# A change to a kernel

A Trainium2 kernel in Tile for eight cores. Each change is traced through the code before it is run; then its result is given, and at the end why.

## The inputs

From the reference program:

~~~python
D_MODEL = 2048
BATCH = 1
SEQ = 512
DEPTH = 1
N_META = 16
CONV_K = 4
GDN_HEADS = 8
GDN_DK = 128
GDN_DV = 128
GDN_CHUNK = 64
GLA_HEADS = 4
GLA_DK = 128
GLA_DV = 256
GLA_CHUNK = 16
GLA_GATE_RANK = 16
GLA_GATE_NORMALIZER = 16.0
GDN_QK = GDN_HEADS * GDN_DK
GDN_V = GDN_HEADS * GDN_DV
GLA_QK = GLA_HEADS * GLA_DK
GLA_V = GLA_HEADS * GLA_DV
MIX_WIDTH = GDN_V + GLA_V
D_FF = -(-8 * D_MODEL // (3 * 256)) * 256
IN_SPLITS = (2 * GDN_QK + GDN_V, GDN_V, GDN_HEADS, GDN_HEADS, GLA_QK, GLA_QK, GLA_V, GLA_V, GLA_GATE_RANK)
D_IN = sum(IN_SPLITS)
IN_OFFSETS = tuple(int(i) for i in np.cumsum(IN_SPLITS)[:-1])
NORM_EPS = 1e-6
kernel_name = "hybrid_gdn_gla_meta_block"
_first_inputs = setup_float32
_narrow_inputs = setup_float32
~~~

The reference program's inputs, by name, type and shape, before any split over the cores:

~~~text
x: bfloat16 [1, 512, 2048]
meta_tokens: bfloat16 [16, 2048]
attn_norm_w: bfloat16 [1, 2048]
w_in: bfloat16 [1, 2048, 7200]
gdn_conv_w: bfloat16 [1, 4, 3072]
gdn_a_log: bfloat16 [1, 8]
gdn_dt_bias: bfloat16 [1, 8]
gdn_norm_w: bfloat16 [1, 128]
gla_gate_w2: bfloat16 [1, 16, 512]
gla_gate_b: bfloat16 [1, 512]
gla_norm_w: bfloat16 [1, 256]
w_out: bfloat16 [1, 2048, 2048]
ffn_norm_w: bfloat16 [1, 2048]
w_gate: bfloat16 [1, 2048, 5632]
w_up: bfloat16 [1, 2048, 5632]
w_down: bfloat16 [1, 5632, 2048]
final_norm_w: bfloat16 [2048]
~~~

## The kernel

This version passes the check below. Parts that the changes do not touch are left out, as marked.

~~~python
from concourse import mybir
import concourse.bass as bass
F32, BF, U16 = mybir.dt.float32, mybir.dt.bfloat16, mybir.dt.uint16
ALU = mybir.AluOpType
AF = mybir.ActivationFunctionType
ALL = ("core_a", "core_b", "hbm")
QUAD = ("core_a", "core_b")
GROUPS = [list(range(8))]
def input_shard_spec():
    return {
        "gdn_a_log": (None, ALL),
        "gdn_dt_bias": (None, ALL),
        "gla_gate_w2": (None, None, QUAD),
        "gla_gate_b": (None, QUAD),
        "ffn_norm_w": (None, ALL),
        "final_norm_w": (ALL,),
        "w_out": (None, None, ALL),
        "w_gate": (None, None, ALL),
        "w_up": (None, None, ALL),
        "w_down": (None, None, ALL),
    }
def kernel(tc, ins, outs):
    nc = tc.nc
    V, A, P, T = nc.vector, nc.scalar, nc.gpsimd, nc.tensor
    EPS = 1e-6
# ... lines 26 to 28 left out
    HALF = [(0, 272), (272, 256)]
    CH = [[0, 1, 2], [3, 4]]
    import contextlib
    es = contextlib.ExitStack()
    with es:
# ... lines 34 to 39 left out
        def sb(shape, dt, name, tag=None):
            return cst.tile(shape, dt, name=name, tag=tag or name)
        TWO = set("gX osq vn0 vn1 Tm0 TTm0 Tm1 TTm1".split())
        CM = set("xr sc se ss ft1 ft2".split())
        ALIAS = {"ot1": "gkd", "l2ln": "gab", "gs1": "gab", "silu01": "silu00", "silu11": "silu10", "gE2": "gng", "l2sq": "ss", "l2ex": "ss"}
# ... lines 45 to 48 left out
        def tmp(shape, dt, tag, bufs=None):
            tg = ALIAS.get(tag, tag)
            if tg in CM:
                return cm.tile(shape, dt, name=tag, tag=tg, bufs=2)
            return wk.tile(shape, dt, name=tag, tag=tg, bufs=bufs or (2 if tg in TWO else 1))
        def pt(shape, tag, dt=F32):
            return ps.tile(shape, dt, name=tag, tag=tag, bufs=2)
        def pj(shape, dt=F32):
            return pt(shape, "pj", dt)
        def pl(shape, dt=F32):
            return pt(shape, "pl", dt)
        act = A.activation
        def rsqrt(dst, src, scale, ln, post=None):
            act(ln, src, AF.Ln, scale=scale, bias=eps_t[0 : src.shape[0]])
            if post is None:
                act(dst, ln, AF.Exp, scale=-0.5)
            else:
                act(dst, ln, AF.Exp, scale=-0.5, bias=post)
        def sigmoid(x, n):
            c = tmp([128, n], BF, "sc")
            V.tensor_scalar_max(c[:], x, -40.0)
            e = tmp([128, n], F32, "se")
            act(e[:], c[:], AF.Exp, scale=-1.0)
            act(e[:], e[:], AF.Ln, bias=1.0)
            s = tmp([128, n], BF, "ss")
            act(s[:], e[:], AF.Exp, scale=-1.0)
            return s
        x_all = sb([128, 16 * 640], BF, "x_all", "xs")
        x_sb = [x_all[:, 2048 * t : 2048 * t + 2048] for t in range(4)]
        xm = sb([128, 2048], BF, "xm", "w_gr")
# ... lines 79 to 86 left out
        S = nc.sync
        S.dma_start(out=rowsA[:], in_=ins["attn_norm_w"][0].rearrange("(k p) -> k p", p=128))
        S.dma_start(out=x_sb[0][:], in_=xin[:, 0])
        for i in range(3):
            A.dma_start(out=rows[4 * i : 4 + 4 * i], in_=ins["gdn_conv_w"][0, :, bass.ds(pid * 128 + 1024 * i, 128)])
        S.dma_start(out=xm[112:128], in_=ins["meta_tokens"][:, :])
        S.dma_start(out=x_sb[1][:], in_=xin[:, 1])
        A.dma_start(out=rows[12:13], in_=ins["gdn_norm_w"][:, :])
        A.dma_start(out=rows[13:15], in_=ins["gla_norm_w"][0].rearrange("(k p) -> k p", p=128))
        A.dma_start(out=rows[15:17], in_=ins["ffn_norm_w"][0].rearrange("(k p) -> k p", p=128))
        A.preload_act_table_set("natural_log_exp_and_others")
        def load_w(name, off, width=128):
            t = sb([128, 16, width], BF, name)
            S.dma_start(out=t[:], in_=w_in[:, :, off])
            return t
        w_k = load_w("w_k", bass.ds(pid * 128 + 1024, 128))
        S.dma_start(out=w_s[:, :, 0:16], in_=w_in[:, :, 7184:7200])
        S.dma_start(out=w_s[:, :, 16:32], in_=w_in[:, :, 4096:4112])
        S.dma_start(out=sc2[:, 0:1], in_=ins["gdn_a_log"][0:1, 0:1].broadcast_to([128, 1]))
        S.dma_start(out=sc2[:, 1:2], in_=ins["gdn_dt_bias"][0:1, 0:1].broadcast_to([128, 1]))
        S.dma_start(out=x_sb[2][:], in_=xin[:, 2])
        S.dma_start(out=x_sb[3][:], in_=xin[:, 3])
        w_q = load_w("w_q", bass.ds(pid * 128, 128))
        w_v = load_w("w_v", bass.ds(pid * 128 + 2048, 128))
        S.dma_start(out=w2[0:16], in_=ins["gla_gate_w2"][0])
        S.dma_start(out=w2[16:17], in_=ins["gla_gate_b"][:, :])
# ... lines 113 to 115 left out
        w_z = load_w("w_z", bass.ds(pid * 128 + 3072, 128))
        w_gr = load_w("w_gr", bass.ds(lh * 256 + 6160, 256), 256)
        x_own = sb([128, 4, 256], BF, "x_own")
        S.dma_start(out=x_own[:], in_=xin[:, :, bass.ds(pid * 256, 256)])
        fw = sb([128, 256], BF, "fw")
        S.dma_start(out=fw[:], in_=ins["final_norm_w"][:].unsqueeze(0).broadcast_to([128, 256]))
        w_o = sb([128, 16, 256], BF, "w_o")
        S.dma_start(out=w_o[:], in_=ins["w_out"][0].rearrange("(k p) c -> p k c", p=128))
# ... lines 124 to 127 left out
        def load_gate_up():
            t = sb([128, 16, 640], BF, "w_u", "xs")
            for k in range(4):
                S.dma_start(out=w_g[k][:], in_=gsrc[:, 4 * k : 4 * k + 4, 0:640])
                S.dma_start(out=t[:, 4 * k : 4 * k + 4], in_=usrc[:, 4 * k : 4 * k + 4, 0:640])
            return t
        def load_wgu():
            t = sb([128, 16, 2, 64], BF, "w_gu", "junk")
            S.dma_start(out=t[:, :, 0], in_=gsrc[:, :, 640:704])
            S.dma_start(out=t[:, :, 1], in_=usrc[:, :, 640:704])
            return t
        def load_wd(after):
            src = ins["w_down"][0].rearrange("(r q) c -> q r c", r=8)
            for k in range(6):
                t = sb([128, 8, 256], BF, f"w_d{k}", ("w_q", "w_k", "w_v", "w_z", "w_gk", "w_gq")[k])
                kp = 128 if k < 5 else 64
                if k == 5:
                    V.memset(t[64:128], 0.0)
                ld = S.dma_start(out=t[0:kp], in_=src[128 * k : 128 * k + kp])
                tc.add_manual_dep(ld.ins, after.name, mybir.DependencyInfo(mybir.DependencyClass.Sync, mybir.DependencyReason.DATA), reason="keep the exchange's DMA path free")
                w_d.append(t)
        ones_b = sb([128, 128], BF, "ones_b")
        V.memset(ones_b[:], 1.0)
        ident = sb([128, 128], BF, "ident")
        def sel(out, in_, op, base, cm, pattern):
            P.affine_select(out=out, in_=in_, pattern=pattern, compare_op=op, fill=0.0, base=base, channel_multiplier=cm)
        sel(ident[:], ones_b[:], ALU.is_equal, 0, 1, [[-1, 128]])
        U_b = sb([128, 128], BF, "U_b")
        SL_b = sb([128, 128], BF, "SL_b")
        SU_b = sb([128, 128], BF, "SU_b")
        Mc = sb([128, 9, 128], BF, "Mc")
        vmask = sb([128, 3], F32, "vmask")
        LEV = (64, 32, 16, 8, 4, 2, 1)
        bd = {1: ident, 128: ones_b}
        ML, MU = {}, {}
        def late_consts():
            sel(U_b[:], ones_b[:], ALU.is_ge, 0, -1, [[1, 128]])
            sel(SL_b[:], ones_b[:], ALU.is_gt, 0, 1, [[-1, 128]])
            P.tensor_sub(SU_b[:], U_b[:], ident[:])
            for s_ in (2, 4, 8, 16, 32, 64):
                t = sb([128, 128], BF, f"bd{s_}")
                v = t[:].rearrange("p (b s) -> p b s", s=s_)
                o = ones_b[:].rearrange("p (b s) -> p b s", s=s_)
                nb = 128 // s_
                sel(v, o, ALU.is_ge, 0, 1, [[-s_, nb], [0, s_]])
                sel(v, v, ALU.is_ge, s_ - 1, -1, [[s_, nb], [0, s_]])
                bd[s_] = t
            for h in (1, 2, 4, 8, 16, 32, 64):
                d = sb([128, 128], BF, f"dd{h}", "ddt" if h < 8 else None)
                P.tensor_sub(d[:], bd[2 * h][:], bd[h][:])
                u = sb([128, 128], BF, f"mu{h}")
# ... lines 179 to 181 left out
            for l, h in enumerate(LEV):
                mv = Mc[:, l].rearrange("p (b t h) -> p b t h", t=2, h=h)
                sl = SL_b[:].rearrange("p (b t h) -> p b t h", t=2, h=h)
                ub = U_b[:].rearrange("p (b t h) -> p b t h", t=2, h=h)
                bh = bd[h][:].rearrange("p (b t h) -> p b t h", t=2, h=h)
                for t, src in ((0, sl), (1, ub)):
                    P.tensor_mul(mv[:, :, t], src[:, :, t], bh[:, :, t])
            P.tensor_copy(Mc[:, 7], U_b[:])
            P.tensor_copy(Mc[:, 8], SL_b[:])
            P.memset(vmask[:], 1.0)
            sel(vmask[:, 0:1], vmask[:, 0:1], ALU.is_gt, 16, -1, [[0, 1]])
        eps_t = sb([128, 1], F32, "eps_t")
        V.memset(eps_t[:], EPS)
        lq_t = sb([128, 1], F32, "lq_t")
        import math
        V.memset(lq_t[:], -0.5 * math.log(128.0))
        wz = sb([128, 512], BF, "wz", "raw0")
        V.memset(wz[:], 0.0)
        pw_ = ps.tile([128, 512], F32, name="warm", tag="g1", bufs=2)
        for _ in range(12):
            T.matmul(pw_[:], lhsT=wz[:, 0:128], rhs=wz[:], start=True, stop=True)
        pr = pl([128, 16], BF)
        T.transpose(pr[:], rowsA[:], ident[0:16, 0:16])
        vecA = sb([128, 16], F32, "vecA")
        V.tensor_copy(vecA[:], pr[:])
        vec = sb([128, 17], F32, "vec")
        diag = sb([128, 12, 128], BF, "diag")
        def row_consts():
            pr = pl([128, 17], BF)
            T.transpose(pr[:], rows[:], ident[0:17, 0:17])
            V.tensor_copy(vec[:], pr[:])
            for i in (4, 5, 6, 7, 0, 1, 2, 3, 8, 9, 10, 11):
                if i < 4:
                    act(diag[:, i], ident[:], AF.Copy, scale=vec[:, i : i + 1])
                else:
                    V.tensor_scalar_mul(diag[:, i], ident[:], vec[:, i : i + 1])
        nea = sb([128, 1], F32, "nea")
        dtb = sb([128, 1], F32, "dtb")
        ssq = sb([128, 5], F32, "ssq")
        rst = sb([128, 5], F32, "rst")
        rst0 = sb([16, 1], F32, "rst0")
        rb = sb([128, 528], F32, "rb")
        V.memset(ssq[:], 1.0)
        def stats(t):
            src = xm if t == 0 else x_sb[t - 1]
            n = 128
            if t != 1:
                junk = sb([128, 2048], BF, "junk")
                act(junk[0:n], src[:], AF.Square, accum_out=ssq[0:n, t : t + 1])
            else:
                junk = sb([128, 2048], BF, f"junkv{t}", "G2_1" if t < 3 else "xm")
                V.scalar_tensor_tensor(out=junk[0:n], in0=src[:], scalar=1.0, in1=src[:], op0=ALU.mult, op1=ALU.mult, accum_out=ssq[0:n, t : t + 1])
        xT = sb([128, 16, 528], BF, "xT")
        lns = sb([128, 8], F32, "lns")
        def hilo(src, nm):
            n = src.shape[1]
            t = cst.tile([128, 2, n], BF, name=nm, tag=nm)
            V.tensor_copy(t[:, 0], src)
            V.tensor_sub(t[:, 1], src, t[:, 0])
            return t
        def bcast_cols(dst, src, sels, ptile, nm):
            hl = hilo(src, nm)
            p = ptile([128, sum(x.shape[1] for x in sels)])
            o = 0
            for c, x in enumerate(sels):
                n = x.shape[1]
                for t in range(2):
                    T.matmul(p[:, o : o + n], lhsT=hl[:, t, c : c + 1].broadcast_to([128, 128]), rhs=x, start=(t == 0), stop=(t == 1))
                o += n
            A.copy(dst, p[:])
            return hl
        def prep(h):
            c0, n = HALF[h]
            for kt in range(16):
                p = (pl if h or kt % 2 else pj)([128, 384], BF)
                blocks = [xm, x_sb[0], x_sb[1]] if h == 0 else [x_sb[2], x_sb[3]]
                for t, b in enumerate(blocks):
                    T.transpose(p[:, 128 * t : 128 * t + 128], b[:, kt * 128 : kt * 128 + 128], ident[:])
                o = 112 if h == 0 else 0
                if kt % 2:
                    act(xT[:, kt, c0 : c0 + n], p[:, o : o + n], AF.Copy, scale=vecA[:, kt : kt + 1])
                else:
                    V.tensor_scalar_mul(xT[:, kt, c0 : c0 + n], p[:, o : o + n], vecA[:, kt : kt + 1])
            cs = CH[h]
            for t in cs:
# ... lines 267 to 269 left out
            if h == 0:
                hl = bcast_cols(rb[:, 0:272], rst[:, 0:3], [ident[:, 112:128], ident[:], ident[:]], pl, "rhl0")
                p = pl([16, 1])
                for t in range(2):
                    T.matmul(p[:], lhsT=ident[:, 112:128], rhs=hl[:, t, 0:1], start=(t == 0), stop=(t == 1))
                V.tensor_copy(rst0[:], p[:])
            else:
                bcast_cols(rb[:, 272:528], rst[:, 3:5], [ident[:], ident[:]], pl, "rhl1")
        raw = [sb([128, 531], BF, f"raw{i}") for i in range(3)]
        for r_ in raw:
            V.memset(r_[:, 0:3], 0.0)
        gq = sb([128, 272], BF, "gq")
        gk = sb([128, 272], BF, "gk")
        zs = sb([128, 512], BF, "zs")
        rs_ = sb([128, 2, 256], BF, "rs_")
        sT = sb([128, 5, 32], F32, "sT")
# ... lines 286 to 295 left out
        MAINC = [(16, 256), (272, 256)]
        def proj(w, c0, n):
            p = pj([128, n])
            for kt in range(16):
                T.matmul(p[:], lhsT=w[:, kt], rhs=xT[:, kt, c0 : c0 + n], start=(kt == 0), stop=(kt == 15))
            return p
        def padded(t, h):
            if h == 0:
                return [((0, 16), t[:, 0:16]), ((16, 272), t[:, 128:384])]
            return [((0, 256), t[:, 384:640])]
        def proj_small(h):
            chs = CH[h]
            p = pj([128, len(chs), 32])
            for i, c in enumerate(chs):
                m, cs = (16, 0) if c == 0 else (128, 16 + 128 * (c - 1))
                for kt in range(16):
                    T.matmul(p[0:m, i], lhsT=xT[:, kt, cs : cs + m], rhs=w_s[:, kt], start=(kt == 0), stop=(kt == 15))
            o = 1 - h
            if h == 0:
                V.tensor_scalar_mul(sT[0:16, 0], p[0:16, 0], rst0[:])
            c = chs[o]
            V.tensor_mul(sT[:, c : c + 2], p[:, o : o + 2], rst[:, c : c + 2].unsqueeze(2).broadcast_to([128, 2, 32]))
        def low_rank():
            V.tensor_copy(lrs[:, 0], sT[:, 0, 0:16])
            V.tensor_copy(lrs[:, 1:3], sT[:, bass.ds(1 + 2 * hf, 2), 0:16])
            p = pl([16, 3, 128], BF)
            for c in range(3):
                T.transpose(p[:, c], lrs[:, c], ident[:])
            V.tensor_copy(lrT[0:16], p[:].rearrange("p a b -> p (a b)"))
        silu = {}
        def proj_conv(i, h):
            c0, n = HALF[h]
            w = (w_q, w_k, w_v)[i]
            p = proj(w, c0, n)
            V.tensor_mul(raw[i][:, 3 + c0 : 3 + c0 + n], p[:], rb[:, c0 : c0 + n])
            yield
            pc = pt([128, n], "pl" if h and i != 1 else "g1")
            for k in range(4):
                T.matmul(pc[:], lhsT=diag[:, 4 * i + k], rhs=raw[i][:, c0 + k : c0 + k + n], start=(k == 0), stop=(k == 3))
            sg = sigmoid(pc[:], n)
            if i == 2:
                for (a, b), dst in padded(vT, h):
                    V.tensor_mul(dst, sg[:, a:b], pc[:, a:b])
            else:
                s = tmp([128, n], BF, f"silu{i}{h}")
                V.tensor_mul(s[:], sg[:], pc[:])
                silu[i, h] = s
        def l2norm(i, h):
            c0, n = HALF[h]
            dstt = (qT, kT)[i]
            s = silu[i, h]
            sq = tmp([128, n], BF, "l2sq")
            V.tensor_mul(sq[:], s[:], s[:])
            pn = pt([128, n], "pl" if h and i != 1 else "g1")
            T.matmul(pn[:], lhsT=ones_b[:], rhs=sq[:], start=True, stop=True)
            ln = tmp([128, n], F32, "l2ln")
            ex = tmp([128, n], BF, "l2ex")
            rsqrt(ex[:], pn[:], 1.0, ln[:], lq_t[:] if i == 0 else None)
            for (a, b), dst in padded(dstt, h):
                V.tensor_mul(dst, s[:, a:b], ex[:, a:b])
        rbG = sb([128, 272], F32, "rbG")
        rstG = sb([128, 2], F32, "rstG")
        def own_tokens():
            t = sb([128, 16, 272], BF, "xG", "G2_1")
            for a in range(4):
                V.tensor_copy(t[:, 4 * a : 4 * a + 4, 16:272], xT[:, 4 * a : 4 * a + 4, bass.ds(hf * 256 + 16, 256)])
            V.tensor_copy(t[:, :, 0:16], xT[:, :, 0:16])
            V.tensor_copy(rbG[:, 0:16], rb[:, 0:16])
            V.tensor_copy(rbG[:, 16:272], rb[:, bass.ds(hf * 256 + 16, 256)])
            V.tensor_copy(rstG[:], rst[:, bass.ds(hf * 2 + 1, 2)])
            return t
        def projG(w, c0):
            p = pj([128, 272 - c0])
            for kt in range(16):
                T.matmul(p[:], lhsT=w(kt), rhs=xG[:, kt, c0:272], start=(kt == 0), stop=(kt == 15))
            return p
        def proj_gk():
            p = projG(lambda kt: w_gk[:, kt], 0)
            V.tensor_mul(gk[:], p[:], rbG[:])
        def proj_gq():
            p = projG(lambda kt: w_gq[:, kt], 16)
            V.scalar_tensor_tensor(out=gq[:, 16:272], in0=p[:], scalar=128.0**-0.5, in1=rbG[:, 16:272], op0=ALU.mult, op1=ALU.mult)
        vmT = sb([128, 2, 16], BF, "vmT")
        def proj_gv():
            p = pj([128, 2, 16])
            for d in range(2):
                for kt in range(16):
                    T.matmul(p[:, d], lhsT=w_gv[:, kt, 128 * d : 128 * d + 128], rhs=xG[:, kt, 0:16], start=(kt == 0), stop=(kt == 15))
            V.tensor_mul(vmT[:], p[:], rbG[:, 0:16].unsqueeze(1).broadcast_to([128, 2, 16]))
            p = pl([16, 2, 128], BF)
            for d in range(2):
                T.transpose(p[:, d], vmT[:, d], ident[:])
            A.copy(v_gla[0:16, 0], p[:].rearrange("p a b -> p (a b)"))
            for c in (1, 2):
                m = 128
                cs = 16 + 128 * (c - 1)
                p = pj([m, 256])
                for kt in range(16):
                    T.matmul(p[:], lhsT=xG[:, kt, cs : cs + m], rhs=w_gv[:, kt], start=(kt == 0), stop=(kt == 15))
                act(v_gla[0:m, c], p[:], AF.Copy, scale=rstG[:, c - 1 : c])
        def gate(p, rbs, dst, col, after=None):
            x = tmp([128, 256], BF, "xr")
            V.tensor_mul(x[:], p[:], rbs)
            sg = sigmoid(x[:], 256)
            with tc.issue_after(after) if after else contextlib.nullcontext():
                V.scalar_tensor_tensor(out=dst, in0=sg[:], scalar=vec[:, col : col + 1], in1=x[:], op0=ALU.mult, op1=ALU.mult)
        def proj_z(h, after=None):
            m0, mn = MAINC[h]
            gate(proj(w_z, m0, mn), rb[:, m0 : m0 + mn], zs[:, 256 * h : 256 * h + 256], 12, after)
        def proj_gr(d, after=None):
            if True:
                gate(projG(lambda kt: w_gr[:, kt, 128 * d : 128 * d + 128], 16), rbG[:, 16:272], rs_[:, d], 13 + d, after)
        S_f = sb([128, 128], F32, "S_f")
        S_b = sb([128, 128], BF, "S_b")
        V.memset(S_f[:], 0.0)
        V.memset(S_b[:], 0.0)
        SG_f = sb([128, 256], F32, "SG_f")
        SG_m = sb([128, 256], F32, "SG_m")
        SG_b = sb([128, 2, 256], BF, "SG_b")
        SG_x = sb([128, 256], BF, "SG_x")
        flags = sb([128, 4, 2], F32, "flags")
        V.memset(flags[:, :, 0:1], 0.0)
        V.memset(flags[:, :, 1:2], 1.0)
        hfv = sb([128, 2], F32, "hfv")
        V.tensor_copy(hfv[:, 0:1], flags[:, 0, bass.ds(hf, 1)])
        V.tensor_copy(hfv[:, 1:2], flags[:, 0, bass.ds(1 - hf, 1)])
        mx = [sb([128, 256], BF, f"mx{h}") for h in range(2)]
        mxg = sb([128, 2, 256], BF, "mxg")
        def c3(t, n):
            return t.unsqueeze(1).broadcast_to([128, n, 128])
        st = [None, None]
        def gdn_intra(h):
            def at(shape, dt=F32):
                return pt(shape, f"g{h}", dt)
            def tm(shape, dt, tag):
                return tmp(shape, dt, tag + str(h))
            chs = CH[h]
            n = len(chs)
            main = [i for i, c in enumerate(chs) if c > 0]
            sm = tm([128, 8, n], F32, "sm")
            y, m_, sp, g, beta, nbeta = (sm[:, j] for j in range(6))
            vm = vmask[:, 0:n] if h == 0 else vmask[:, 1:3]
            ab = tm([128, n, 2], F32, "absel")
            V.tensor_copy(ab[:, :, 0:1], sT[:, chs[0] : chs[0] + n, bass.ds(pid + 16, 1)])
            V.tensor_copy(ab[:, :, 1:2], sT[:, chs[0] : chs[0] + n, bass.ds(pid + 24, 1)])
            V.tensor_scalar_add(y, ab[:, :, 0], dtb[:])
            V.scalar_tensor_tensor(out=m_, in0=y, scalar=-1.0, in1=y, op0=ALU.mult, op1=ALU.min)
            act(sp, m_, AF.Exp)
            act(sp, sp, AF.Ln, bias=1.0)
            V.scalar_tensor_tensor(out=sp, in0=y, scalar=0.0, in1=sp, op0=ALU.max, op1=ALU.add)
            V.scalar_tensor_tensor(out=g, in0=sp, scalar=nea[:], in1=vm, op0=ALU.mult, op1=ALU.mult)
            act(beta, ab[:, :, 1], AF.Exp, scale=-1.0)
            V.tensor_scalar_add(beta, beta, 1.0)
            V.reciprocal(beta, beta)
            V.tensor_mul(beta, beta, vm)
            V.tensor_scalar_mul(nbeta, beta, -1.0)
            ghl = tm([128, 2, n], BF, "ghl")
            glo = tm([128, n], F32, "glo")
# ... lines 454 to 461 left out
            def gsum(out, lhsT):
                for t in range(2):
                    T.matmul(out.rearrange("p a b -> p (a b)"), lhsT=lhsT, rhs=Gu[:, t].rearrange("p a b -> p (a b)"), start=(t == 0), stop=(t == 1))
# ... lines 465 to 468 left out
            D, DT = tm([128, n, 128], BF, "D"), tm([128, n, 128], BF, "DT")
# ... lines 470 to 473 left out
            pc = at([128, 3, n])
            for j, m in enumerate((U_b, SL_b, ones_b)):
                for t in range(2):
                    T.matmul(pc[:, j], lhsT=m[:], rhs=ghl[:, t], start=(t == 0), stop=(t == 1))
# ... lines 478 to 481 left out
            pg = pl([128, n, 128])
            gsum(pg[:], ones_b[:])
            eg = tm([128, n, 128], BF, "eg")
            act(eg[:], pg[:], AF.Exp)
            qkv_t = {}
            def qkv():
# ... lines 488 to 491 left out
                for i, c in enumerate(chs):
                    T.transpose(pk[:, i], kT[:, 128 * c : 128 * c + 128], ident[:])
                kbg, kd, vb = (tm([128, n, 128], BF, nm) for nm in ("kbg", "kd", "vb"))
                for i in range(n):
# ... lines 496 to 498 left out
                for i, c in enumerate(chs):
                    T.transpose(pv[:, i], vT[:, 128 * c : 128 * c + 128], ident[:])
                for i in range(n):
                    act(vb[:, i], pv[:, i], AF.Copy, scale=beta[:, i : i + 1])
                pqk = pl([128, n, 128])
                for i, c in enumerate(chs):
                    T.matmul(pqk[:, i], lhsT=kT[:, 128 * c : 128 * c + 128], rhs=qT[:, 128 * c : 128 * c + 128], start=True, stop=True)
                QKT = tm([128, n, 128], BF, "QKT")
                V.tensor_mul(QKT[:], pqk[:], DT[:])
                qkv_t.update(qd=qd, kbg=kbg, kd=kd, vb=vb, QKT=QKT)
            if h:
                yield
            pkk = at([128, n, 128])
            for i, c in enumerate(chs):
                kc = kT[:, 128 * c : 128 * c + 128]
                T.matmul(pkk[:, i], lhsT=kc, rhs=kc, start=True, stop=True)
            N = tm([128, n, 128], BF, "N")
            for i in range(n):
                V.scalar_tensor_tensor(out=N[:, i], in0=pkk[:, i], scalar=nbeta[:, i : i + 1], in1=D[:, i], op0=ALU.mult, op1=ALU.mult)
            pnt = at([128, n, 128], BF)
            for i in range(n):
                T.transpose(pnt[:, i], N[:, i], ident[:])
            NT = tm([128, n, 128], BF, "NT")
            A.copy(NT[:], pnt[:])
            B8 = c3(bd[8][:], n)
            P1, P1T = (tm([128, n, 128], BF, nm) for nm in ("P1", "P1T"))
            V.tensor_mul(P1[:], N[:], B8)
            V.tensor_mul(P1T[:], NT[:], B8)
            def mm2(pairs):
                p = at([128, n, 128])
                for i in range(n):
                    for j, (l, r) in enumerate(pairs):
                        T.matmul(p[:, i], lhsT=ident[:] if l is ident else l[:, i], rhs=ident[:] if r is ident else r[:, i], start=(j == 0), stop=(j == len(pairs) - 1))
                return p
            def step_pow(Pm, PmT, nm):
                a, b = mm2([(PmT, Pm)]), mm2([(Pm, PmT)])
                Q, QT = tm([128, n, 128], BF, nm), tm([128, n, 128], BF, nm + "T")
                A.copy(Q[:], a[:])
                V.tensor_copy(QT[:], b[:])
                return Q, QT
            def step_x(X, XT, Pm, PmT, nm):
                a, b = mm2([(ident, X), (PmT, X)]), mm2([(Pm, XT)])
                Q, QT = tm([128, n, 128], BF, nm), tm([128, n, 128], BF, nm + "T")
                A.copy(Q[:], a[:])
                V.tensor_add(QT[:], b[:], XT[:])
                return Q, QT
            if h:
                yield
            else:
                qkv()
            P2, P2T = step_pow(P1, P1T, "P2")
            a, b = mm2([(ident, ident), (ident, P1), (ident, P2), (P1T, P2)]), mm2([(ident, ident), (ident, P1T), (ident, P2T), (P1, P2T)])
            X2, X2T = tm([128, n, 128], BF, "X2"), tm([128, n, 128], BF, "X2T")
            A.copy(X2[:], a[:])
            V.tensor_copy(X2T[:], b[:])
            P4, P4T = step_pow(P2, P2T, "P4")
            Tm, TT = step_x(X2, X2T, P4, P4T, "X")
            for s_ in (8, 16, 32, 64):
                if s_ == 8 and h:
                    yield
                    qkv()
                py = mm2([(NT, Tm)])
                Y = tm([128, n, 128], BF, "Y")
                V.tensor_mul(Y[:], py[:], c3(ML[s_][:], n))
                b, T0 = mm2([(Y, TT)]), TT
                if s_ < 64:
                    a = mm2([(ident, Tm), (TT, Y)])
                    Tm = tm([128, n, 128], BF, "Tm")
                    A.copy(Tm[:], a[:])
                TT = tm([128, n, 128], BF, "TTm")
# ... lines 569 to 574 left out
        def gdn_scan(h):
            def at(shape, dt=F32):
                return pt(shape, f"g{h}", dt)
# ... lines 578 to 581 left out
            for i, c in enumerate(chs):
                pu = at([128, 128])
                T.matmul(pu[:], lhsT=TT[:, i], rhs=vb[:, i], start=True, stop=False)
                T.matmul(pu[:], lhsT=nw[:, i], rhs=S_b[:], start=False, stop=True)
                vn = tmp([128, 128], BF, f"vn{h}")
                A.copy(vn[:], pu[:])
                if c > 0:
                    T.matmul(po[:, 128 * mi : 128 * mi + 128], lhsT=S_b[:], rhs=qd[:, i], start=True, stop=False)
                    T.matmul(po[:, 128 * mi : 128 * mi + 128], lhsT=vn[:], rhs=QKT[:, i], start=False, stop=True)
                    mi += 1
                if c == 4:
                    break
                pS = at([128, 128])
                T.matmul(pS[:], lhsT=kd[:, i], rhs=vn[:], start=True, stop=True)
                V.scalar_tensor_tensor(out=S_b[:], in0=S_f[:], scalar=ec[:, 2, i : i + 1], in1=pS[:], op0=ALU.mult, op1=ALU.add)
                V.scalar_tensor_tensor(out=S_f[:], in0=S_f[:], scalar=ec[:, 2, i : i + 1], in1=pS[:], op0=ALU.mult, op1=ALU.add)
            st[h] = (po, at)
        def gdn_out(h):
            po, at = st[h]
            o_norm([po[:]], 128.0, [zs[:, 256 * h : 256 * h + 256]], [mx[h][:]], at)
        def o_norm(parts, width, gate, dst, at):
            pn = at([128, 256])
            for j, p in enumerate(parts):
                sq = tmp([128, 256], BF, "osq")
                act(sq[:], p, AF.Square)
                T.matmul(pn[:], lhsT=ones_b[:], rhs=sq[:], start=(j == 0), stop=(j == len(parts) - 1))
            ts = []
            for p, g in zip(parts, gate):
                t = tmp([128, 256], BF, f"ot{len(ts)}")
                V.tensor_mul(t[:], p, g)
                ts.append(t)
            ln = tmp([128, 256], F32, "oln")
            rr = tmp([128, 256], BF, "orr")
# ... lines 615 to 619 left out
        def gla():
# ... lines 621 to 635 left out
            def expo(l0, nl):
                p = at([128, nl, 2, 128])
                for i, c in enumerate(mains):
                    T.matmul(p[:, :, i], lhsT=la_t[:, c], rhs=Mc[:, l0 : l0 + nl], start=True, stop=True)
                return p
# ... lines 641 to 646 left out
            for l0 in (0, 2, 4, 6):
                nl = min(2, 7 - l0)
                pe = expo(l0, nl)
                X = tmp([128, 2, 2, 128], BF, "gX", 4)
# ... lines 651 to 660 left out
        def gla_state():
# ... lines 662 to 665 left out
            E = tmp([128, 16], F32, "Em")
# ... lines 667 to 684 left out
        def gla_scores():
# ... lines 686 to 696 left out
            def keep(l0, p):
                for j in range(min(2, 7 - l0)):
                    V.copy_predicated(sc[:], MU[LEV[l0 + j]][:].bitcast(U16).unsqueeze(1).broadcast_to([128, 2, 128]), p[:, j])
            for l0 in (0, 2, 4, 6):
                nl = min(2, 7 - l0)
                X = Xs[l0 // 2]
# ... lines 703 to 705 left out
                    def vv(t):
                        return t.rearrange("p c (b t h) -> p (c b) t h", t=2, h=hh)
# ... lines 708 to 719 left out
        def gla_out():
# ... lines 721 to 730 left out
            for i in range(2):
                for d in range(2):
                    o = pod[:, d, 128 * i : 128 * i + 128]
                    T.matmul(o, lhsT=SG_b[:, i, 128 * d : 128 * d + 128], rhs=qg[:, i], start=True, stop=False)
                    T.matmul(o, lhsT=v_gla[:, 1 + i, 128 * d : 128 * d + 128], rhs=sc[:, i], start=False, stop=True)
            o_norm([pod[:, 0], pod[:, 1]], 256.0, [rs_[:, 0], rs_[:, 1]], [mxg[:, 0], mxg[:, 1]], at)
        def exchange(dst, src, stream, **kw):
            with tc.collective(replica_groups=GROUPS, shared_outs=[dst], sems=1, stream=stream) as cc:
                (recv,) = cc.sems
                inc = cc.remote_dma_broadcast_einops(dst, src, remote_sem=recv, **kw)
                send = next(i for i in reversed(nc.cur_bb.bb.instructions) if i.engine == mybir.EngineType.Pool)
                cc.wait_inc(recv, inc, acquire=[dst])
            return send
        def allgather(dst, src, stream):
            return exchange(dst, src, stream, repeat="R p f -> S p R f")
        def alltoall(dst, src, stream):
            exchange(dst, src, stream, rearrange="R p S f -> S p R f")
        def own_x():
            for j in range(2):
                p = pl([128, 512], BF)
                for t in range(4):
                    T.transpose(p[:, 128 * t : 128 * t + 128], x_own[:, t, 128 * j : 128 * j + 128], ident[:])
                V.tensor_copy(xoT[:, j], p[:])
        def split2(dst, n, s):
            m = s.shape[1]
            V.tensor_copy(dst[:, n : n + m], s)
            V.tensor_sub(dst[:, n + m : n + 2 * m], s, dst[:, n : n + m])
        def outproj(h):
            hft = sb([128, 2, 256], F32, f"hft{h}", "hft")
            sqs = []
            tag = "pj" if h else "g0"
            pp = [pt([128, 256], tag) for _ in range(2)]
            for j in range(2):
                for r in range(8):
                    last = T.matmul(pp[j][:], lhsT=w_o[:, r, 128 * j : 128 * j + 128], rhs=G1d[:, h, r], start=(r == 0), stop=False)
                yield last.ins
            for j in range(2):
                p = pp[j]
                for r in range(4):
                    for d in range(2):
                        last = T.matmul(p[:], lhsT=w_o[:, 8 + 2 * r + d, 128 * j : 128 * j + 128], rhs=G1g[:, 2 * r + h, d], start=False, stop=(r == 3 and d == 1))
                hf_ = hft[:, j]
                V.tensor_add(hf_, p[:], xoT[:, j, 256 * h : 256 * h + 256])
                sq = tmp([128, 256], BF, "xr")[:]
                act(sq, hf_, AF.Square)
                sqs.append(sq)
                V.tensor_scalar_mul(pay[h][:, 256 * j : 256 * j + 256], hf_, vec[:, 15 + j : 16 + j])
                A.copy(hb[h][:, j], hf_)
            pq = pt([128, 2], tag)
            for i in range(2):
                for j in range(2):
                    T.matmul(pq[:, i : i + 1], lhsT=sqs[j][:, 128 * i : 128 * i + 128], rhs=ones_b[:, 0:1], start=(j == 0), stop=(j == 1))
            split2(pay[h], 512, pq[:])
            yield last.ins
        def ffn_norm(h):
            s, r, ln = (sb([128, 2], F32, f"{nm}{h}") for nm in ("fss", "frs", "fln"))
            first = V.tensor_reduce(out=s[:], in_=G2[h][:, :, 512:516].rearrange("p r (a c) -> p c r a", a=2), axis=mybir.AxisListType.XY, op=ALU.add)
            rsqrt(r[:], s[:], 1.0 / 2048, ln[:])
            bcast_cols(rb2[h], r[:], [ident[:], ident[:]], pj, f"fhl{h}")
            return first.ins
        def gateup(h):
            g = G2[h]
            def pf(shape):
                return pt(shape, ("g0", "g1")[h])
            def mm(p, w):
                last = None
                for kt in range(16):
                    i = T.matmul(p, lhsT=w(kt), rhs=g[:, kt // 2, 256 * (kt % 2) : 256 * (kt % 2) + 256], start=(kt == 0), stop=(kt == 15))
                    last = i if kt == 3 else last
                return last.ins
            V.memset(actt[h][64:128, 0], 0.0)
            for j, ct in enumerate((5, 0, 1, 2, 3, 4)):
                t1, t2 = tmp([128, 256], BF, "ft1"), tmp([128, 256], BF, "ft2")
                pg_ = pf([128, 256])
                if ct < 5:
                    last = mm(pg_[:], lambda kt: w_g[kt // 4][:, kt % 4, 128 * ct : 128 * ct + 128])
                    V.tensor_mul(t1[:], pg_[:], rb2[h])
                    yield last
                    pu_ = pf([128, 256])
                    mm(pu_[:], lambda kt: w_u[:, kt, 128 * ct : 128 * ct + 128])
                    s1 = sigmoid(t1[:], 256)
                    V.tensor_mul(s1[:], s1[:], t1[:])
                    V.tensor_mul(t2[:], pu_[:], rb2[h])
                    V.tensor_mul(actt[h][:, j], s1[:], t2[:])
                else:
                    last = mm(pg_[:], lambda kt: w_gu[:, kt].rearrange("p a c -> p (a c)"))
                    V.tensor_mul(t1[:], pg_[:], rb2[h])
                    s1 = sigmoid(t1[:], 256)
                    V.tensor_mul(s1[0:64], s1[0:64], t1[0:64])
                    V.tensor_mul(actt[h][0:64, j], s1[0:64], t1[64:128])
                yield last
        def send_act(h, a):
            return allgather(GA[h][a][:].rearrange("p r j n -> p r (j n)"), actt[h][:, 3 * a : 3 * a + 3].rearrange("p j n -> p (j n)"), f"act{h}{a}")
        def down(c):
            h, i = c // 2, c % 2
            p = pt([128, 256], "pj")
            for j, k in enumerate((5, 0, 1, 2, 3, 4)):
                for r in range(8):
                    T.matmul(p[:], lhsT=GA[h][j // 3][:, r, j % 3, 128 * i : 128 * i + 128], rhs=w_d[k][:, r], start=(j == 0 and r == 0), stop=(j == 5 and r == 7))
                if j == 0:
                    for q in range(2):
                        T.matmul(p[:, 128 * q : 128 * q + 128], lhsT=hb[h][:, q, 128 * i : 128 * i + 128], rhs=ident[:], start=False, stop=False)
            ss, s, r, ln = (sb([128, 1], F32, f"{nm}{c}") for nm in ("zss", "zs2", "zr2", "zln"))
            jk = sb([128, 256], BF, f"zjk{c}", "zs")
            act(jk[:], p[:], AF.Square, accum_out=ss[:])
            V.tensor_mul(pay2[c][:, 0:256], p[:], fw[:])
            split2(pay2[c], 256, ss[:])
            allgather(G3[c], pay2[c][:], f"fin{c}")
            V.tensor_reduce(out=s[:], in_=G3[c][:, :, 256:258], axis=mybir.AxisListType.XY, op=ALU.add)
            rsqrt(r[:], s[:], 1.0 / 2048, ln[:])
            o = zo[h][:, i]
            V.tensor_scalar_mul(o, G3[c][:, :, 0:256], r[:])
            S.dma_start(out=outs[0][0, 128 * c : 128 * c + 128], in_=o.rearrange("p r f -> p (r f)"))
        def run(g):
            for _ in g:
                pass
        prep(0)
        row_consts()
        run(proj_conv(1, 0))
        late_consts()
        proj_small(0)
        V.tensor_copy(dtb[:], sc2[:, 1:2])
        act(nea[:], sc2[:, 0:1], AF.Exp)
        V.tensor_scalar_mul(nea[:], nea[:], -1.0)
        l2norm(1, 0)
        run(proj_conv(0, 0))
        run(proj_conv(2, 0))
        l2norm(0, 0)
        prep(1)
        for _ in gdn_intra(0):
# ... lines 861 to 870 left out
        gla_state()
        intra1 = gdn_intra(1)
        next(intra1)
        scores = gla_scores()
        next(scores)
        proj_gr(0)
        glo = gla_out()
        first = next(glo)
        with tc.issue_after(first):
            for _ in scores:
                pass
        proj_gr(1, first)
        proj_z(0, first)
        with tc.issue_after(first):
            gdn_out(0)
        G1d = sb([128, 2, 8, 256], BF, "G1d", "G2_1")
        allgather(G1d[:, 0], mx[0][:], "g1a")
        for _ in glo:
            pass
        G1g = sb([128, 8, 2, 256], BF, "G1g", "w_gv")
        sent = allgather(G1g[:].rearrange("p r a b -> p r (a b)"), mxg[:].rearrange("p a b -> p (a b)"), "g1g")
        tc.hold_ready_signals(GROUPS, sent, stream="g2a")
        w_u = load_gate_up()
        w_gu = load_wgu()
        xoT = sb([128, 2, 512], BF, "xoT", "w_gr")
        own_x()
        with tc.issue_after(first):
            run(proj_conv(1, 1))
            l2norm(1, 1)
            convs = [proj_conv(i, 1) for i in (0, 2)]
            for g in convs:
                next(g)
        proj_z(1)
        out0 = outproj(0)
        last = next(out0)
        with tc.issue_after(last):
            next(intra1)
        next(out0)
        pay = [sb([128, 516], BF, "pay0", "raw1")]
        hb = [sb([128, 2, 256], BF, "hb0", "rs_")]
        rb2a = sb([128, 2, 256], F32, "rb2a", "x_own")
        rb2 = [rb2a[:, 0], rb2a[:, 1]]
        last = next(out0)
        with tc.issue_after(last):
            next(intra1)
            for g in convs:
                run(g)
        G2 = [sb([128, 8, 516], BF, "G2_0", "xT")[:]]
        allgather(G2[0], pay[0][:], "g2a")
        load_wd(ffn_norm(0))
        actt = [sb([128, 6, 256], BF, f"act{h}", ("diag", "v_gla")[h]) for h in range(2)]
        gu0 = gateup(0)
        last = next(gu0)
        with tc.issue_after(last):
            l2norm(0, 1)
            for _ in intra1:
                pass
            gdn_scan(1)
            gdn_out(1)
        allgather(G1d[:, 1], mx[1][:], "g1b")
        hb.append(sb([128, 2, 256], BF, "hb1", "qT"))
        pay.append(sb([128, 516], BF, "pay1", "raw0"))
        out1 = outproj(1)
        next(out1)
        next(out1)
        last = next(out1)
        G2.append(sb([128, 8, 516], BF, "G2_1", "G2_1")[:])
        allgather(G2[1], pay[1][:], "g2b")
        wks.close()
        lt = es.enter_context(tc.sbuf_pool(name="lt", bufs=1))
        GA = [[lt.tile([128, 8, 3, 256], BF, name=f"GA0{a}", tag=f"GA0{a}") for a in range(2)], []]
        for a in range(2):
            for j in range(4 if a == 0 else 6):
                with tc.issue_after(last) if (a, j) >= (1, 3) else contextlib.nullcontext():
                    next(gu0)
            send_act(0, a)
        ffn_norm(1)
        pay2 = [sb([128, 258], BF, f"py2{c}", ("kT", "vT", "gq", "gk")[c]) for c in range(4)]
        G3 = [sb([128, 8, 258], BF, f"G3_{c}", ("w_o", "w_gr")[c])[:] for c in range(2)]
        zo = [sb([128, 2, 8, 256], BF, "zout0", "w_gv")]
        gu1 = gateup(1)
        next(gu1)
        with tc.issue_after(next(gu1)):
            down(0)
            down(1)
        GA[1] = [sb([128, 8, 3, 256], BF, f"GA1{a}", ("xT", "xs")[a]) for a in range(2)]
        for a in range(2):
            for _ in range(3 if a == 0 else 6):
                next(gu1)
            send_act(1, a)
        G3 += [sb([128, 8, 258], BF, f"G3_{c}", f"w_g{c}")[:] for c in range(2, 4)]
        zo.append(sb([128, 2, 8, 256], BF, "zout1", "G2_1"))
        down(2)
        down(3)
~~~

## The check

Each version is built for the chip and then run in the instruction-level simulator with its race detector on. The run must end, and the outputs must be finite and agree with the reference within bounds. A version can fail by a data race, a semaphore race, a deadlock, NaN or inf, wrong values, a read of memory that it has not written, or a refusal by the build. The simulator fills memory that was never written with NaN and refuses most reads of bytes that still belong to an earlier tile. Tile gives a tile its slot at its first write; tiles of one tag take their slots in the order in which the code first writes them, while other ready work may be reordered; a deadlock over slots is found when the kernel is built. The race detector takes semaphore waits and drains, with what follows from them, as order. Queue order serves between TensorE's matmuls and transposes, except in the row-tile case below; on another engine it does not order a compute instruction's write after an earlier compute instruction's read, whatever the distance. It also counts as data races, when nothing orders them, two engines on one PSUM bank and 32-partition quadrant, reads included; two matmuls from different row tiles of one tiling mode into one bank and quadrant; and two Pool instructions in which different Q7 cores both read or both write the same 16 partitions, the cores being counted from each operand's start partition. A wait on an engine's compute instruction covers its earlier compute instructions. Most reads of SBUF or PSUM bytes last written under another tensor's name are refused, padding included.

## Change 1, to the kernel above

~~~diff
--- before.py
+++ after.py
@@ -198,7 +198,7 @@
         wz = sb([128, 512], BF, "wz", "raw0")
         V.memset(wz[:], 0.0)
         pw_ = ps.tile([128, 512], F32, name="warm", tag="g1", bufs=2)
-        for _ in range(12):
+        for _ in range(9):
             T.matmul(pw_[:], lhsT=wz[:, 0:128], rhs=wz[:], start=True, stop=True)
         pr = pl([128, 16], BF)
         T.transpose(pr[:], rowsA[:], ident[0:16, 0:16])
@@ -225,11 +225,11 @@
         def stats(t):
             src = xm if t == 0 else x_sb[t - 1]
             n = 128
-            if t != 1:
+            if t not in (1, 4):
                 junk = sb([128, 2048], BF, "junk")
                 act(junk[0:n], src[:], AF.Square, accum_out=ssq[0:n, t : t + 1])
             else:
-                junk = sb([128, 2048], BF, f"junkv{t}", "G2_1" if t < 3 else "xm")
+                junk = sb([128, 2048], BF, f"junkv{t}", "G2_1")
                 V.scalar_tensor_tensor(out=junk[0:n], in0=src[:], scalar=1.0, in1=src[:], op0=ALU.mult, op1=ALU.mult, accum_out=ssq[0:n, t : t + 1])
         xT = sb([128, 16, 528], BF, "xT")
         lns = sb([128, 8], F32, "lns")
@@ -399,6 +399,11 @@
             sg = sigmoid(x[:], 256)
             with tc.issue_after(after) if after else contextlib.nullcontext():
                 V.scalar_tensor_tensor(out=dst, in0=sg[:], scalar=vec[:, col : col + 1], in1=x[:], op0=ALU.mult, op1=ALU.mult)
+        def proj_z1():
+            m0, mn = MAINC[1]
+            p = proj(w_z, m0, mn)
+            yield
+            gate(p, rb[:, m0 : m0 + mn], zs[:, 256:512], 12)
         def proj_z(h, after=None):
             m0, mn = MAINC[h]
             gate(proj(w_z, m0, mn), rb[:, m0 : m0 + mn], zs[:, 256 * h : 256 * h + 256], 12, after)
@@ -424,6 +429,12 @@
         def c3(t, n):
             return t.unsqueeze(1).broadcast_to([128, n, 128])
         st = [None, None]
+        hook = {}
+        def keep_warm(n):
+            p = pj([128, 256])
+            with tc.issue_after(hook[1].ins):
+                for _ in range(n):
+                    T.matmul(p[:], lhsT=ones_b[:], rhs=Mc[:, 0:2], start=True, stop=True)
         def gdn_intra(h):
             def at(shape, dt=F32):
                 return pt(shape, f"g{h}", dt)
@@ -514,7 +525,9 @@
                 T.matmul(pkk[:, i], lhsT=kc, rhs=kc, start=True, stop=True)
             N = tm([128, n, 128], BF, "N")
             for i in range(n):
-                V.scalar_tensor_tensor(out=N[:, i], in0=pkk[:, i], scalar=nbeta[:, i : i + 1], in1=D[:, i], op0=ALU.mult, op1=ALU.mult)
+                last = V.scalar_tensor_tensor(out=N[:, i], in0=pkk[:, i], scalar=nbeta[:, i : i + 1], in1=D[:, i], op0=ALU.mult, op1=ALU.mult)
+            if h:
+                yield last.ins
             pnt = at([128, n, 128], BF)
             for i in range(n):
                 T.transpose(pnt[:, i], N[:, i], ident[:])
@@ -528,19 +541,23 @@
                 p = at([128, n, 128])
                 for i in range(n):
                     for j, (l, r) in enumerate(pairs):
-                        T.matmul(p[:, i], lhsT=ident[:] if l is ident else l[:, i], rhs=ident[:] if r is ident else r[:, i], start=(j == 0), stop=(j == len(pairs) - 1))
+                        hook[h] = T.matmul(p[:, i], lhsT=ident[:] if l is ident else l[:, i], rhs=ident[:] if r is ident else r[:, i], start=(j == 0), stop=(j == len(pairs) - 1))
                 return p
             def step_pow(Pm, PmT, nm):
                 a, b = mm2([(PmT, Pm)]), mm2([(Pm, PmT)])
                 Q, QT = tm([128, n, 128], BF, nm), tm([128, n, 128], BF, nm + "T")
                 A.copy(Q[:], a[:])
                 V.tensor_copy(QT[:], b[:])
+                if h:
+                    keep_warm(3)
                 return Q, QT
             def step_x(X, XT, Pm, PmT, nm):
                 a, b = mm2([(ident, X), (PmT, X)]), mm2([(Pm, XT)])
                 Q, QT = tm([128, n, 128], BF, nm), tm([128, n, 128], BF, nm + "T")
                 A.copy(Q[:], a[:])
                 V.tensor_add(QT[:], b[:], XT[:])
+                if h:
+                    keep_warm(8)
                 return Q, QT
             if h:
                 yield
@@ -551,6 +568,8 @@
             X2, X2T = tm([128, n, 128], BF, "X2"), tm([128, n, 128], BF, "X2T")
             A.copy(X2[:], a[:])
             V.tensor_copy(X2T[:], b[:])
+            if h:
+                keep_warm(3)
             P4, P4T = step_pow(P2, P2T, "P4")
             Tm, TT = step_x(X2, X2T, P4, P4T, "X")
             for s_ in (8, 16, 32, 64):
@@ -786,18 +805,19 @@
             s, r, ln = (sb([128, 2], F32, f"{nm}{h}") for nm in ("fss", "frs", "fln"))
             first = V.tensor_reduce(out=s[:], in_=G2[h][:, :, 512:516].rearrange("p r (a c) -> p c r a", a=2), axis=mybir.AxisListType.XY, op=ALU.add)
             rsqrt(r[:], s[:], 1.0 / 2048, ln[:])
+            yield first.ins
             bcast_cols(rb2[h], r[:], [ident[:], ident[:]], pj, f"fhl{h}")
-            return first.ins
         def gateup(h):
             g = G2[h]
             def pf(shape):
                 return pt(shape, ("g0", "g1")[h])
             def mm(p, w):
-                last = None
+                ret = []
                 for kt in range(16):
                     i = T.matmul(p, lhsT=w(kt), rhs=g[:, kt // 2, 256 * (kt % 2) : 256 * (kt % 2) + 256], start=(kt == 0), stop=(kt == 15))
-                    last = i if kt == 3 else last
-                return last.ins
+                    if kt in (3, 15):
+                        ret.append(i.ins)
+                return ret
             V.memset(actt[h][64:128, 0], 0.0)
             for j, ct in enumerate((5, 0, 1, 2, 3, 4)):
                 t1, t2 = tmp([128, 256], BF, "ft1"), tmp([128, 256], BF, "ft2")
@@ -814,6 +834,7 @@
                     V.tensor_mul(actt[h][:, j], s1[:], t2[:])
                 else:
                     last = mm(pg_[:], lambda kt: w_gu[:, kt].rearrange("p a c -> p (a c)"))
+                    yield last
                     V.tensor_mul(t1[:], pg_[:], rb2[h])
                     s1 = sigmoid(t1[:], 256)
                     V.tensor_mul(s1[0:64], s1[0:64], t1[0:64])
@@ -839,8 +860,10 @@
             V.tensor_reduce(out=s[:], in_=G3[c][:, :, 256:258], axis=mybir.AxisListType.XY, op=ALU.add)
             rsqrt(r[:], s[:], 1.0 / 2048, ln[:])
             o = zo[h][:, i]
-            V.tensor_scalar_mul(o, G3[c][:, :, 0:256], r[:])
-            S.dma_start(out=outs[0][0, 128 * c : 128 * c + 128], in_=o.rearrange("p r f -> p (r f)"))
+            dst = outs[0][0, 128 * c : 128 * c + 128].rearrange("p (r f) -> p r f", r=8)
+            for a, q in ((0, S), (4, A)):
+                V.tensor_scalar_mul(o[:, a : a + 4], G3[c][:, a : a + 4, 0:256], r[:])
+                q.dma_start(out=dst[:, a : a + 4], in_=o[:, a : a + 4])
         def run(g):
             for _ in g:
                 pass
@@ -900,12 +923,17 @@
             convs = [proj_conv(i, 1) for i in (0, 2)]
             for g in convs:
                 next(g)
-        proj_z(1)
+        z1 = proj_z1()
+        next(z1)
         out0 = outproj(0)
         last = next(out0)
         with tc.issue_after(last):
+            first = next(intra1)
+        with tc.issue_after(first):
+            run(z1)
+        last = next(out0)
+        with tc.issue_after(last):
             next(intra1)
-        next(out0)
         pay = [sb([128, 516], BF, "pay0", "raw1")]
         hb = [sb([128, 2, 256], BF, "hb0", "rs_")]
         rb2a = sb([128, 2, 256], F32, "rb2a", "x_own")
@@ -917,10 +945,13 @@
                 run(g)
         G2 = [sb([128, 8, 516], BF, "G2_0", "xT")[:]]
         allgather(G2[0], pay[0][:], "g2a")
-        load_wd(ffn_norm(0))
+        fn0 = ffn_norm(0)
+        load_wd(next(fn0))
         actt = [sb([128, 6, 256], BF, f"act{h}", ("diag", "v_gla")[h]) for h in range(2)]
         gu0 = gateup(0)
-        last = next(gu0)
+        last, full = next(gu0)
+        with tc.issue_after(full):
+            run(fn0)
         with tc.issue_after(last):
             l2norm(0, 1)
             for _ in intra1:
@@ -940,17 +971,20 @@
         lt = es.enter_context(tc.sbuf_pool(name="lt", bufs=1))
         GA = [[lt.tile([128, 8, 3, 256], BF, name=f"GA0{a}", tag=f"GA0{a}") for a in range(2)], []]
         for a in range(2):
-            for j in range(4 if a == 0 else 6):
+            for j in range(5 if a == 0 else 6):
                 with tc.issue_after(last) if (a, j) >= (1, 3) else contextlib.nullcontext():
                     next(gu0)
             send_act(0, a)
-        ffn_norm(1)
+        fn1 = ffn_norm(1)
+        next(fn1)
         pay2 = [sb([128, 258], BF, f"py2{c}", ("kT", "vT", "gq", "gk")[c]) for c in range(4)]
         G3 = [sb([128, 8, 258], BF, f"G3_{c}", ("w_o", "w_gr")[c])[:] for c in range(2)]
         zo = [sb([128, 2, 8, 256], BF, "zout0", "w_gv")]
         gu1 = gateup(1)
+        with tc.issue_after(next(gu1)[1]):
+            run(fn1)
         next(gu1)
-        with tc.issue_after(next(gu1)):
+        with tc.issue_after(next(gu1)[1]):
             down(0)
             down(1)
         GA[1] = [sb([128, 8, 3, 256], BF, f"GA1{a}", ("xT", "xs")[a]) for a in range(2)]
~~~

### Trace

1. Hunks in order.
- Warm-up matmuls go from 12 to 9, on `pw_` (tag g1).
- `stats(4)` moves from ScalarE and `junk` to VectorE and `junkv4`, tag G2_1.
- New `proj_z1` splits projection from gate; it holds a pj bank across a yield.
- New `hook` and `keep_warm`: dummy matmuls into a pj tile, reading `ones_b` and `Mc[:, 0:2]`.
- `gdn_intra(1)` gains a yield after N; `mm2` records its last matmul; `keep_warm` is called in `step_pow`, `step_x` and after X2.
- `ffn_norm` becomes a generator, yielding before its broadcast.
- `mm` returns a list of two instructions; `gateup` gains one yield for ct 5.
- `down` halves the final scale and sends two DMAs, from sync and scalar.
- The driver code is re-sequenced to match.

2. Warm-up. `wz` is memset before the matmuls and `pw_` is never read, so the count carries no value. Harmless.

3. `stats(4)`. Does tag G2_1 hold it in a legal order? `junkv4` is 2048 x 2 = 4096 B per partition; xG in the same tag is 16 x 272 x 2 = 8704 B, so the slot does not grow. Where `prep` calls `stats` is left out. `own_tokens` copies the `xT` columns of the half that `hf` picks, which may be prep(1)'s, so it comes after prep(1) in the code, and xG's first write follows `junkv4`'s. `junkv4` depends only on `x_sb[3]` and the slot left by `junkv1`. `ssq[0:n, 4:5]` still receives a sum of squares, fp32, and the operands have the form already used for t = 1. `junkv4` is never read, so no stale read arises. Closed on the printed lines.

4. `proj_z1`. Can its held pj bank block anything? `next(z1)` writes one pj tile. Then `next(out0)` makes two g0 tiles (`tag = "pj" if h else "g0"`, h = 0) and writes the first, and `next(intra1)` writes only pkk in g1. `run(z1)` then reads p by `V.tensor_mul(x[:], p[:], rbs)`. No pj tile is first written in between, and pj has two slots. The gate's VectorE work is queued behind the last N, which needs pkk, which waits behind out0's first eight matmuls, which need G1d. None of these needs the gate, so there is no cycle. The xr tiles of `outproj` come at its third resume, after the gate's. `zs[:, 256:512]` is written before gdn_out(1) reads it, and `load_wd`, which reuses w_z's tag, comes later.

5. Yield count of `gdn_intra(1)`, from the printed yields. Stops: A before pkk, B after N (new), C before P2, D at s_ = 8. The driver's resumes: first to A; `first = next(intra1)` to B; under `issue_after(last)` to C; after out0's third stop to D; the loop finishes. B yields `last.ins`, a VectorE instruction, as `issue_after(first)` needs. C and D are discarded. For h = 0 the new yield is guarded by `if h`. out0 is resumed three times and has three yields (j = 0, j = 1, end). Matches.

6. `keep_warm`. Is `hook[1]` set? Each call follows an `mm2`, whose loop assigns `hook[h]` with h = 1. Are the operands written? `ones_b` is memset; `Mc` levels 0 and 1 are filled for both t halves, over all 128 columns, by the `tensor_mul(mv[:, :, t], ...)` loop in `late_consts`. The output [128, 256] fp32 is 1 KiB, inside one bank; the contraction is 128 on both sides, both bf16. The moving operand is [128, 2, 128] against a 2-D output: 256 elements each, contiguous. `expo` uses the same operand with a 3-D output. The Trainium skill gives limits on column count and bank, which 256 meets; whether a builder check compares the ranks is not printed, and this is left as residual risk.

7. `keep_warm` and PSUM. Does an unread tile jam pj? Four calls write 3, 3, 3 and 8 matmuls into four successive pj tiles over two slots; each is freed when its matmuls end, since nothing reads it. Rewrites inside one tile are TensorE on TensorE with full rows, where queue order serves; the PSUM page of the Trainium skill says those writes land in issue order. The values are finite and unused. The edge goes to an earlier matmul in the code, so no loop forms. By then z1's and the convolutions' pj tiles have been read. An outer `issue_after` only adds edges to another earlier matmul.

8. `ffn_norm` and `gateup`. Is `rb2[h]` written before it is read? For h = 0: `next(fn0)` does the reduction and rsqrt and yields the reduction's instruction to `load_wd`. `last, full = next(gu0)` traces the ct 5 matmuls and stops before `V.tensor_mul(t1[:], pg_[:], rb2[h])`; `mm` returned the kt 3 and kt 15 matmuls, so the unpacking has two items. `run(fn0)` then copies into `rb2[0]`. The next resume reads it. The h = 1 order is the same: `next(fn1)`, `next(gu1)[1]`, `run(fn1)`, then `next(gu1)`.

9. Deadlock there? The ct 5 tile holds one g0 bank (or g1 for h = 1) until rb2 exists; the broadcast's matmuls use pj and wait on kt 15, rsqrt and a pj slot. kt 15 waits on G2 and weights. For h = 0 the gate of ct 5 is traced after outproj(1) and the second exchange, but gdn_scan(1) uses g1 and out1 uses pj, so neither needs the g0 bank. Tags ft1, ft2, sc, se and ss belong to the cm pool, not the one printed for the other temporaries, and l2norm's ss tiles come before ct 5's sigmoid without needing it. Closed.

10. `gateup` trips. ct 5 yields twice, the other five twice: 12. gu0: 1 + 5 = 6, after ct 5, 0 and 1, so `actt[0]` blocks 0 to 2 are complete when `send_act(0, 0)` reads 0:3; 6 more reach 12, so blocks 3 to 5 are complete. gu1: 1 + 1 + 1 = 3 (ct 0's first stop), + 3 = 6, + 6 = 12. Both agree. The outer `last` in the GA loop is out1's instruction, not a list, so the issue edges take instructions everywhere.

11. `down`. `dst` is [128, 8, 256]; halves 0:4 and 4:8 cover all 2048 columns once. `V.tensor_scalar_mul(o[:, a : a + 4], ...)` writes each half before its DMA, and the DMAs are on SP and ACT, both HWDGE with no cast. The two output regions are disjoint. The keyword `r=8` does not disturb the tile `r`.

12. Weighing. No race, unwritten read or slot cycle was found. The riskiest new access is ct 5's read of `rb2[h]`, moved behind its writer; it closes with `run(fn0)` and `run(fn1)`, traced before the second resume. What remains is the rank mismatch in `keep_warm` and the unseen lines. The forecast is a pass.

Verdict before the run: it passes the check (chance of passing: 82 in 100).

### Result

The version passed the check.

## Why change 1 passed

A near version read memory that it had not written, or went out of bounds:

~~~text
concourse.bass_interp.WorkerFailure: Worker process crashed during simulation: 1 (exit code 1), 2 (exit code 1), 3 (exit code 1), 4 (exit code 1), 5 (exit code 1), 6 (exit code 1), 7 (exit code 1), 8 (exit code 1)
Worker 1 raised RuntimeError: Attempt to read data for sbuf tensor rb2a_1602 (id: 237) accessed memory that's potentially conflicting with
- x_own_156 (line 41, id: 21)
(The other workers' errors are in this exception's `raised`, and on stderr.)
~~~

From that version to this one:

~~~diff
--- before.py
+++ after.py
@@ -835,4 +835,5 @@
                 else:
                     last = mm(pg_[:], lambda kt: w_gu[:, kt].rearrange("p a c -> p (a c)"))
+                    yield last
                     V.tensor_mul(t1[:], pg_[:], rb2[h])
                     s1 = sigmoid(t1[:], 256)
@@ -971,5 +972,5 @@
         GA = [[lt.tile([128, 8, 3, 256], BF, name=f"GA0{a}", tag=f"GA0{a}") for a in range(2)], []]
         for a in range(2):
-            for j in range(4 if a == 0 else 6):
+            for j in range(5 if a == 0 else 6):
                 with tc.issue_after(last) if (a, j) >= (1, 3) else contextlib.nullcontext():
                     next(gu0)
@@ -983,4 +984,5 @@
         with tc.issue_after(next(gu1)[1]):
             run(fn1)
+        next(gu1)
         with tc.issue_after(next(gu1)[1]):
             down(0)
~~~

The easiest place to break was the split of `ffn_norm`: its `bcast_cols(rb2[h], ...)` is now traced by the caller, after the first stop of `gateup`. The order holds because the ct 5 branch has `yield last` directly after its `mm(...)`. So `run(fn0)` traces the copy into `rb2[0]` before `V.tensor_mul(t1[:], pg_[:], rb2[h])` is traced, and Tile, which takes dependencies from the traced accesses, makes the multiply wait for the copy.

The near version lacks that `yield last`. There `next(gu0)` runs past the multiply and on through ct 5's sigmoid before it stops, so `rb2[0]` is read before any write to `rb2a` has been traced. `rb2a` shares the tag `x_own` with the tile `x_own`, whose bytes the slot still holds. The message says exactly this: a read of `rb2a_1602` conflicts with `x_own_156`. The message does not name the instruction; ct 5's multiply for h = 0 is the likely one.

The other two differing lines keep the counts in step: `range(5 ...)` and the extra `next(gu1)` each absorb the added stop. The rule, that most reads of bytes still another tile's are refused, comes from the stated check, and the message shows one such read.

On a chip. No chip run of this version is shown, and a pass in the simulator leaves that open.

The trace in hindsight. The forecast was right. Step 8 decided it: it follows `next(gu0)` to its stop before the read of `rb2[h]`, then `run(fn0)`, then the resume. Step 10's counts recompute correctly: 12 yields, gu0 taking 1 + 5 + 6, gu1 taking 1 + 1 + 1 + 3 + 6.

Step 9's "gdn_scan(1) uses g1 and out1 uses pj, so neither needs the g0 bank" agrees with `f"g{h}"` and `"pj" if h else "g0"`. 

The result settles step 6's doubt over the rank of `Mc[:, 0:2]` against the 2-D output: the build took it. Step 3 rested partly on the left-out lines of `prep`.

To carry over. When a helper is split into a generator so that its final write is traced later, run the consumer generator to its first stop and check that no read of that buffer is traced before the write; then recount every resume that the added yield shifts.
